# A change to a kernel

A Trainium2 kernel in raw Bass. Each change is traced through the code before it is run; then its result is given, and at the end why.

## The inputs

From the reference program:

~~~python
D_MODEL = 1024
BATCH = 1
SEQ = 256
DEPTH = 1
DEC_BATCH = 1
DEC_SEQ = 256
PAST_LEN = 128
PLE_DIM = 256
EPS = 1e-6
CONV_K = 4
SSD_HEADS = 16
SSD_HEAD_DIM = 64
SSD_INNER = SSD_HEADS * SSD_HEAD_DIM
SSD_GROUPS = 4
SSD_STATE = 128
SSD_XBC = SSD_INNER + 2 * SSD_GROUPS * SSD_STATE
SSD_CHUNK = 128
GDN_HEADS = 8
GDN_HEAD_DIM = 128
GDN_INNER = GDN_HEADS * GDN_HEAD_DIM
GDN_CHUNK = 64
PEER_HEADS = 8
PEER_KEYS = 128
PEER_EXPERTS = PEER_KEYS * PEER_KEYS
PEER_QDIM = 256
PEER_TOPK = 16
PEER_BLOCK = 128
IN_SIZES = (SSD_INNER, SSD_XBC, 2 * SSD_HEADS, 3 * GDN_INNER, GDN_INNER, 2 * GDN_HEADS, 2 * GDN_HEADS, D_MODEL, D_MODEL)
IN_COLS = sum(IN_SIZES)
IN_SPLITS = tuple(int(s) for s in np.cumsum(IN_SIZES)[:-1])
kernel_name = 'hybrid_bissd_bigdn_peer_encoder'
~~~

The reference program's inputs, by name, type and shape:

~~~text
x_prompt: float32 [1, 256, 1024]
x_sample: float32 [1, 256, 1024]
p_prompt: float32 [1, 1, 256, 256]
p_sample: float32 [1, 1, 256, 256]
norm_mix: float32 [1, 1024]
w_in: float32 [1, 1024, 9280]
ssd_conv_w: float32 [1, 4, 2048]
ssd_conv_b: float32 [1, 2048]
ssd_a_log: float32 [1, 2, 16]
ssd_dt_bias: float32 [1, 2, 16]
ssd_d: float32 [1, 16]
ssd_norm: float32 [1, 1024]
w_ssd_out: float32 [1, 1024, 1024]
gdn_conv_w: float32 [1, 4, 3072]
gdn_a_log: float32 [1, 2, 8]
gdn_dt_bias: float32 [1, 2, 8]
gdn_norm: float32 [1, 128]
w_gdn_out: float32 [1, 1024, 1024]
w_out: float32 [1, 1024, 1024]
norm_ffn: float32 [1, 1024]
peer_query: float32 [1, 1024, 2048]
peer_keys: float32 [1, 8, 2, 128, 128]
expert_u: float32 [1, 16384, 1024]
expert_v: float32 [1, 16384, 1024]
norm_ple: float32 [1, 1024]
w_ple_gate: float32 [1, 1024, 1024]
w_ple_proj: float32 [1, 256, 1024]
norm_final: float32 [1024]
~~~

## The kernel

This version passes the check below. Parts that the changes do not touch are left out, as marked.

~~~python
import collections
import numpy as np
import concourse.bass as bass
from concourse import mybir
from concourse.alu_op_type import AluOpType as ALU
ACT = mybir.ActivationFunctionType
AX = mybir.AxisListType
F32 = mybir.dt.float32
F32R = mybir.dt.float32r
U32 = mybir.dt.uint32
P = 128
SEQS = 2
L = 256
T = SEQS * L
TT = T // P
TS = L // P
D = 1024
KT = D // P
PLE = 256
EPS = 1e-6
SSD_H, SSD_P, SSD_G, SSD_N = 16, 64, 4, 128
SSD_R = SSD_H // SSD_G
GDN_H, GDN_D = 8, 128
PEER_H, PEER_K, TOPK = 8, 128, 16
NHZ = 2 * PEER_H
HK = PEER_H * TOPK
CW = 512
N_CONV = (SSD_H * SSD_P + 2 * SSD_G * SSD_N + 3 * GDN_H * GDN_D) // P
NEG = -3.0e38
DENSE = 3
# ... lines 31 to 38 left out
COL_SSDN = COL_PLE + KT
COL_GDNN = COL_SSDN + KT
# ... lines 41 to 54 left out
class Steps:
    def __init__(self, eng, sem):
        self.eng, self.sem, self.base, self.k, self.i, self.per = eng, sem, 0, 0, None, 0
# ... lines 58 to 71 left out
class Region:
    def __init__(self, nc, start, end):
        self.nc, self.at, self.end = nc, start, end
    def take(self, name, shape, dt=F32):
        size = 4 * int(np.prod(shape[1:]))
        size += -size % 32
        assert self.at + size <= self.end, (name, self.at + size - self.end)
        t = self.nc.alloc_sbuf_tensor_at(f"{name}_sb", shape, dt, offset=self.at)
        self.at += size
        return t
def bits32(x):
    return x.bitcast(F32)
class M:
    pass
KB = 1024
AT_XT, AT_OG, AT_CH, AT_WORK, AT_END = 57.25, 73.25, 89.25, 169.25, 222.5
AT_SCORES = 57.25
KB_DOWN = 56
# ... lines 90 to 93 left out
def build(nc, ins, outs):
    m = M()
    m.ins, m.outs, m.sems = ins, outs, []
    base = nc.sbuf_base + -nc.sbuf_base % 64
    def sem(name):
        m.sems.append(nc.alloc_semaphore(name=name))
        return m.sems[-1]
    def region(start, end):
        return Region(nc, base + int(start * KB), base + int(end * KB))
    m.sem, m.region = sem, region
    m.held = {e.engine: nc.alloc_semaphore(name=n) for e, n in ((nc.scalar, "act_passed_a_wait"), (nc.gpsimd, "pool_passed_a_wait"), (nc.vector, "dve_passed_a_wait"))}
    r = region(0, AT_XT)
    m.sq = r.take("squares", [P, len(SQUARES), P])
# ... lines 107 to 111 left out
    m.h_region = lambda: Region(nc, h_at, h_at + 16 * KB)
# ... lines 113 to 118 left out
    m.ps = nc.alloc_psum_tensor("ps", [P, 8, CW], F32)
    m.gate_pre = nc.dram_tensor("gate_pre", (SIDE, P, T), F32, kind="Internal").ap()
    m.sum_rows = nc.dram_tensor("decay_sum_rows", (2 * SSD_H, T), F32, kind="Internal").ap()
    m.gain_row = nc.dram_tensor("ple_gain_row", (1, D), F32, kind="Internal").ap()
    m.g_dense = nc.dram_tensor("g_dense", (PEER_K, P, TD), F32, kind="Internal").ap()
# ... lines 124 to 132 left out
        last = pe.matmul(out, al, bh, start=False, stop=k == n - 1)
    return last
def sq(m, name):
    return m.sq[:, SQUARES.index(name), :]
# ... lines 137 to 143 left out
class NormT:
    def __init__(self, nc, m, region, tag, col):
        self.nc, self.m, self.col = nc, m, col
        self.xs = region.take(f"{tag}_scaled", [P, TT, D])
        (self.sq_done, self.ms_done, self.root_done, self.vec, self.scaled, self.turned, self.high_done, self.out_done) = (
            m.sem(f"{tag}_{x}") for x in ("squares_done", "mean_done", "root_done", "vector_steps", "scaled_done", "turned",
                                          "high_done", "low_done"))
    def act(self, act, ready=lambda tt: None, between=lambda: None):
# ... lines 152 to 159 left out
        for kt in range(KT):
            act.wait_ge(self.turned, kt + 1)
            act.activation(m.nh[:, kt, :], m.ps[:, kt, :], ACT.Copy,
                           scale=m.colp[:, self.col + kt:self.col + kt + 1]).then_inc(self.high_done, 1)
    def dve(self, dve):
# ... lines 165 to 172 left out
        for kt in range(KT):
            dve.wait_ge(self.high_done, kt + 1)
            dve.scalar_tensor_tensor(m.nl[:, kt, :], m.ps[:, kt, :], m.colp[:, self.col + kt:self.col + kt + 1],
                                     bits32(m.nh[:, kt, :]), ALU.mult, ALU.subtract).then_inc(self.out_done, 1)
    def pe(self, pe):
        m = self.m
        for tt in range(TT):
            pe.wait_ge(self.scaled, tt + 1)
            for kt in range(KT):
                last = pe.transpose(m.ps[:, kt, tt * P:(tt + 1) * P], self.xs[:, tt, kt * P:(kt + 1) * P], sq(m, "eye"))
                if tt == TT - 1:
                    last.then_inc(self.turned, 1)
class NormTiles(NormT):
    def act(self, act, ready=lambda tt: None, between=lambda: None):
# ... lines 187 to 200 left out
        for kt in range(KT):
            act.wait_ge(self.turned, kt + 1)
            act.activation(m.nh[:, kt, :], m.ps[:, kt, :], ACT.Copy,
                           scale=m.colp[:, self.col + kt:self.col + kt + 1]).then_inc(self.high_done, 1)
    def dve(self, dve, ready=lambda: None):
# ... lines 206 to 209 left out
        def scale(tt):
# ... lines 211 to 215 left out
        for tt in range(1, TT):
            mean(tt)
            scale(tt - 1)
        scale(TT - 1)
        ready()
        for kt in range(KT):
            dve.wait_ge(self.high_done, kt + 1)
            dve.scalar_tensor_tensor(m.nl[:, kt, :], m.ps[:, kt, :], m.colp[:, self.col + kt:self.col + kt + 1],
                                     bits32(m.nh[:, kt, :]), ALU.mult, ALU.subtract).then_inc(self.out_done, 1)
def mixer_stages(nc, m):
    m.xt = m.region(AT_XT, AT_OG).take("ssd_tokens", [P, TT, D])
    at = lambda tile, name, dt: m.region(AT_CH + 2 * tile, AT_CH + 2 * tile + 8).take(f"first_{name}", [P, KT // 2, CW], dt)
    m.first_w, m.first_low, m.first_high = at(CH_K, "weights", F32), at(CH_K, "low", F32R), at(CH_Q, "high", F32R)
    m.og = m.region(AT_OG, AT_CH).take("gdn_tokens", [P, TT, D])
    m.ch = m.region(AT_CH, AT_WORK).take("channels", [P, N_CONV, T])
    r = m.region(AT_END - 4.25, AT_END)
    m.small = r.take("small", [P, TT, 64])
    m.decay = r.take("decay", [P, TT, 48])
    m.edk = r.take("gdn_decays", [P, 4, TT, 16])
    m.ned = r.take("gdn_neg_decay", [P, 2, TT, 16])
    m.sums = r.take("ssd_decay_sums", [P, TT, 2 * SSD_H])
    m.reach = r.take("ssd_reach", [P, TT, SSD_H])
    m.kept = r.take("ssd_kept", [P, TT, SSD_H])
# ... lines 239 to 243 left out
CH_X, CH_K, CH_V, CH_Q, CH_B, CH_C = 0, 8, 16, 24, 32, 36
def project_stage(nc, m):
# ... lines 246 to 248 left out
    x_in = [m.sem(f"tokens{tt}_loaded") for tt in range(TT)]
# ... lines 250 to 253 left out
    NH = GDN_H
# ... lines 255 to 280 left out
    high, low = m.sem("w_high_done"), m.sem("w_low_done")
    prod, taps0, conv, active = m.sem("channels_product"), m.sem("centre_tap"), m.sem("other_taps"), m.sem("channels_active")
    dve_s, gate_steps, act_small, dve_small = (m.sem(x) for x in ("conv_dve_steps", "small_dve_steps", "small_act", "small_dve"))
    exped, gate_out = m.sem("small_exps"), m.sem("gdn_decay_products")
    small_prod, small_out = m.sem("small_product"), m.sem("small_copied")
    small_staged, small_turned = m.sem("small_staged"), m.sem("small_turned")
    squared, summed, rooted, inverted, spread, scaled = (
# ... lines 288 to 293 stand in the diff
    HALF = KT // 2
    def laid(t):
        return t if t < CH_K else t + 16 if t < CH_V else t + 16 if t < CH_Q else t - 8 if t < CH_B else t - 24
    def tap(t, k):
        return par[:, laid(t), k:k + 1]
    def weights_of(c):
        return m.ins["w_conv"][laid(2 * c) // 2].rearrange("p (k n) -> p k n", n=CC)
    def turns_behind(t):
        for n, first in enumerate((CH_X + 6, CH_V + 6, CH_V + 14)):
# ... lines 303 to 305 left out
    def turn(g):
        n, r = divmod(g, 8)
        half, tt = divmod(r, TT)
# ... lines 309 to 321 left out
    with nc.Block() as block:
        @block.sync
        def _(sp):
            def tokens(tt):
                x = m.ins["x_prompt"] if tt < TS else m.ins["x_sample"]
                sp.dma_start(m.h[:, tt, :], x[0, (tt % TS) * P:(tt % TS + 1) * P, :]).then_inc(x_in[tt], 16)
            def load(c):
                sp.dma_start(w[:, c % 2, :, :], weights_of(c)).then_inc(w_in[c % 2], 16)
# ... lines 330 to 332 left out
            sp.dma_start(m.sq[:, 0, :], sq_src[:, 0, :]).then_inc(eye_in, 16)
            sp.dma_start(m.colp[:, :], m.ins["column_params"]).then_inc(col_in, 16)
# ... lines 335 to 339 left out
            sp.dma_start(ws[:, :, :], m.ins["w_small"].rearrange("p (k n) -> p k n", n=64)).then_inc(ws_in, 16)
            load(1)
            sp.dma_start(m.rowp[:, :], m.ins["row_params"].broadcast_to([P, ROWS])).then_inc(const_in, 16)
            sp.dma_start(m.sq[:, 1:len(SQUARES), :], sq_src[:, 1:len(SQUARES), :]).then_inc(const_in, 16)
            sp.wait_ge(part_low, 2)
            load(2)
            for c in range(3, CHUNKS):
                sp.wait_ge(low, c - 2)
                load(c)
                if c == 14:
# ... lines 350 to 355 stand in the diff
            pool.memset(strip[:, :], 0.0).then_inc(zeroed, 1)
            pool.wait_ge(zeroed, 1)
            pool.memset(strip[:, NH - 1:NH], 1.0).then_inc(made, 1)
            for h in range(2):
                ks = slice(h * HALF, (h + 1) * HALF)
                pool.wait_ge(part_high, h + 1)
                pool.tensor_tensor(wl[:, 0, ks, :], w[:, 0, ks, :], bits32(wh[:, 0, ks, :]), ALU.subtract).then_inc(part_low, 1)
            pool.wait_ge(small_high, 1)
            pool.tensor_tensor(wsl[:, :, :], ws[:, :, :], bits32(wsh[:, :, :]), ALU.subtract).then_inc(small_low, 1)
            for c in range(1, CHUNKS):
                pool.wait_ge(high, c)
                pool.tensor_tensor(wl[:, c % 2, :, :], w[:, c % 2, :, :], bits32(wh[:, c % 2, :, :]), ALU.subtract).then_inc(low, 1)
# ... lines 368 to 373 stand in the diff
                j = (t // 2) % 2
                f = slice((t % 2) * P, (t % 2 + 1) * P)
                if t >= 2 and t % 2 == 0:
                    pe.wait_ge(low, t // 2)
# ... lines 378 to 381 left out
            def first(k):
# ... lines 383 to 385 left out
            def spreads(t):
                for n in spreads_behind(t):
# ... lines 388 to 394 left out
                    for last, part in enumerate((norms_h, norms_l)):
                        ins = pe.matmul(m.ps[:, spread_bank(n), :], rows[:, n % NH, :], part[:, :], start=last == 0, stop=last == 1)
                    ins.then_inc(spread, 1)
            pe.wait_ge(eye_in, 16)
            norm.pe(pe)
            for t in range(N_CONV):
# ... lines 401 to 420 left out
                if t == DECAYS_AT:
# ... lines 422 to 424 left out
                    for n, mask in enumerate(("le", "ge", "gt", "lt")):
                        part = g[:, :, 1:3, :] if n % 2 else g[:, :, 0:3:2, :]
# ... lines 427 to 436 left out
                for g in turns_behind(t):
                    base, _, half, tt = turn(g)
# ... lines 439 to 452 left out
        def _(act):
# ... lines 454 to 472 left out
            def copies(t):
                for g in turns_behind(t):
                    if g % 2 == 0:
                        _, out, half, tt = turn(g)
                        act.wait_ge(turned, g + 1)
                        act.activation(out[:, tt, half * CW:(half + 1) * CW], m.ps[:, 6, :], ACT.Copy).then_inc(copied[0], 1)
# ... lines 479 to 481 left out
            act.activation(wsh[:, :, :], ws[:, :, :], ACT.Copy).then_inc(small_high, 1)
            for t in range(N_CONV):
                if t:
                    copies(t - 1)
                if t == 2:
                    act.wait_ge(small_prod, 1)
                    act.activation(small_t[:, :], m.ps[0:64, 6, :], ACT.Copy).then_inc(small_staged, 1)
                if t == 3:
                    act.wait_ge(small_turned, 1)
                    act.activation(m.small[:, :, :], m.ps[:, 7, 0:TT * 64].rearrange("p (t n) -> p t n", n=64),
                                   ACT.Copy).then_inc(small_out, 1)
                act.wait_ge(prod, t + 1)
                act.activation(m.ch[:, t, :], m.ps[:, t % BANKS, :], ACT.Identity, bias=tap(t, 4), scale=tap(t, 2)).then_inc(taps0, 1)
# ... lines 495 to 505 left out
                for n in range(2):
# ... lines 507 to 509 left out
                    if t == NORMS_AT[n] + 1:
                        act.wait_ge(inverted, n + 1)
                        act.activation(norms_h[:, :], norms[:, :], ACT.Copy).then_inc(split_h, 1)
                if t == DECAYS_AT + 1:
                    act.wait_ge(gate_out, 1)
                    sums = m.ps[:, 5, :].rearrange("p (n t a c) -> p n t a c", n=4, t=TT, a=2)
                    for n in range(2):
                        act.activation(m.sums[:, :, n * SSD_H:(n + 1) * SSD_H], sums[:, n, :, 0, :], ACT.Copy)
                    for c in range(TS):
                        act.activation(m.reach[:, c:TT:TS, :], sums[:, 2 + c, c:TT:TS, 0, :], ACT.Exp)
                        act.activation(m.kept[:, c:TT:TS, :], sums[:, 1 - c, c:TT:TS, 0, :], ACT.Exp)
                    act.activation(m.edk[:, :, :, :], sums[:, :, :, 1, :], ACT.Exp).then_inc(act_small, 1)
                if t == ROWS_AT:
                    act.wait_ge(rows_turned, 1)
# ... lines 524 to 529 stand in the diff
            bias = m.rowp[:, ROW_BIAS:ROW_BIAS + 48].unsqueeze(1).broadcast_to([P, TT, 48])
            z, nz, e, s, q = (tmp[:, n, :, :] for n in range(5))
            def gates_first():
                dve.wait_ge(small_out, 1)
                dve.wait_ge(const_in, 32)
                sm.done(dve.tensor_tensor(z, m.small[:, :, 0:48], bias, ALU.add))
# ... lines 536 to 553 left out
            def copies(t):
                for g in turns_behind(t):
                    if g % 2 == 1:
                        _, out, half, tt = turn(g)
                        dve.wait_ge(turned, g + 1)
                        dve.tensor_copy(out[:, tt, half * CW:(half + 1) * CW], m.ps[:, 7, :]).then_inc(copied[1], 1)
            def scale(n):
# ... lines 561 to 565 left out
            for t in range(N_CONV):
# ... lines 567 to 570 left out
                for n in range(2):
# ... lines 572 to 574 left out
                    if t == NORMS_AT[n] + 2:
                        dve.wait_ge(split_h, n + 1)
                        dve.tensor_tensor(norms_l[:, :], norms[:, :], bits32(norms_h[:, :]), ALU.subtract).then_inc(split_l, 1)
# ... lines 578 to 583 left out
                if t == ROWS_AT + 2:
                    dve.wait_ge(rows_turned, 1)
                    forward, backward = m.sums[:, :, 0:SSD_H], m.sums[:, :, SSD_H:2 * SSD_H]
# ... lines 587 to 595 left out
                for n, (k, lo, hi) in enumerate(((0, 2, 0), (1, 1, 0), (3, 0, 1))):
                    yy = y[:, :, lo:L - hi]
                    xx = x[:, :, 0:L - lo] if lo else x[:, :, hi:L]
                    op = dve.scalar_tensor_tensor(yy, xx, tap(t, k), yy, ALU.mult, ALU.add)
                    if n < 2:
                        st.done(op)
                    else:
                        op.then_inc(conv, 1)
            copies(N_CONV - 1)
# ... lines 605 to 615 stand in the diff
        self.wh, self.wl = ([slots[b % len(slots)][part] for b in range(self.PER)] for part in range(2))
        self.out = r.take(f"{tag}_gate_out", [P, T])
        self.loaded, self.high_done, self.low_done, self.filled, self.copied, self.stored = (
            m.sem(f"{tag}_gate_{x}") for x in ("loaded", "high_done", "low_done", "product", "copied", "stored"))
    def sp(self, sp, beside=lambda q: None):
# ... lines 621 to 631 stand in the diff
                load(q + 1)
            sp.wait_ge(self.copied, q + 2)
            sp.dma_start(self.m.gate_pre[self.first + q], self.out[:, :]).then_inc(self.stored, 16)
            beside(q)
        sp.wait_ge(self.stored, 16 * (n + 1))
    def high(self, act, i, b):
        hold(act, self.m, self.loaded, i * (16 * self.PER) + 16 * (b + 1))
        if not self.two:
            hold(act, self.m, self.filled, i * self.PER + (b + 1))
        elif i or b:
            act.wait_ge(self.filled, i * self.PER + b)
        act.activation(self.wh[b][:, :, :], self.w[:, :, :], ACT.Copy).then_inc(self.high_done, 1)
    def low(self, dve, i, b):
        dve.wait_ge(self.high_done, i * self.PER + (b + 1))
        dve.tensor_tensor(self.wl[b][:, :, :], self.w[:, :, :], bits32(self.wh[b][:, :, :]), ALU.subtract).then_inc(self.low_done, 1)
    def copy(self, act, i, b):
        hold(act, self.m, self.filled, i * self.PER + (b + 2))
        hold(act, self.m, self.stored, i * (16 * self.PER) + 16 * (b + 1))
        act.activation(self.out[:, :], self.m.ps[:, 7, :], ACT.Copy).then_inc(self.copied, 1)
    def pe(self, pe, i, b, first, last):
        m = self.m
        if first == 0:
            pe.wait_ge(self.low_done, i * self.PER + (b + 1))
            pe.wait_ge(self.copied, i * self.PER + (b + 1))
        for n in range(first, last):
            k, part = divmod(n, 3)
            ins = pe.matmul(m.ps[:, 7, :], (self.wl if part == 2 else self.wh)[b][:, k, :], (m.nl if part == 1 else m.nh)[:, k, :],
                            start=n == 0, stop=n == 3 * KT - 1)
        if last == 3 * KT:
            ins.then_inc(self.filled, 1)
def ssd_stage(nc, m):
    regions = [m.region(AT_OG, AT_CH), m.region(AT_WORK, AT_END - 4.25)]
    per = lambda name, shape: [regions[1].take(f"{name}{s}", shape) for s in range(SEQS)]
    sems = lambda name: [m.sem(f"ssd_{name}{s}") for s in range(SEQS)]
    sum_rows = [regions[0].take(f"decay_rows{s}", [P, 2, SSD_R, L]) for s in range(SEQS)]
    e, mix = per("decay_between", [P, TS, SSD_R, P]), per("mix", [P, TS, SSD_R, P])
    sc, bt = per("masked_scores", [P, 2, TS, P]), per("b_tokens", [P, TS, P])
    xw, xd, state, y = (per(name, [P, TS, SSD_R * SSD_P]) for name in ("x_weighed", "x_skip", "state", "y_far"))
    (rows_in, scored, b_turned, b_copied, masked, limited, decayed, scaled, mixed, x_done, skip_done, state_done, state_copied,
     far_done, far_scaled, y_done, y_taken, out_done) = (
        sems(x) for x in ("rows_loaded", "scored", "b_turned", "b_copied", "scores_masked", "limited", "decayed",
# ... lines 673 to 684 stand in the diff
    by_head = lambda x: x.rearrange("p t (h c) -> p t h c", c=SSD_P)
    with nc.Block() as block:
        @block.sync
        def _(sp):
            rows = m.sum_rows.rearrange("(d h) t -> d h t", d=2)
            def load(g, s):
                for d in range(2):
                    src = rows[d, heads(g), s * L:(s + 1) * L].unsqueeze(0).broadcast_to([P, SSD_R, L])
                    sp.dma_start(sum_rows[s][:, d, :, :], src).then_inc(rows_in[s], 16)
# ... lines 694 to 698 left out
            for g, s in UNITS[:SEQS]:
                load(g, s)
            side.sp(sp, beside)
        @block.scalar
        def _(act):
            def turned(g, s):
                act.wait_ge(b_turned[s], g + 1)
                if g:
                    act.wait_ge(state_done[s], g)
# ... lines 708 to 719 stand in the diff
                for t in range(TS):
                    for h in range(SSD_R):
                        col = g * SSD_R + h
                        last = act.activation(e[s][:, t, h, :], e[s][:, t, h, :], ACT.Exp, bias=m.sums[:, TS * s + t, col:col + 1])
                last.then_inc(decayed[s], 1)
            def states(g, s):
# ... lines 726 to 745 stand in the diff
        def _(pool):
            def tokens(g, s):
                x = by_head(x_of(g, s))
                if g:
                    pool.wait_ge(state_done[s], g)
                reach = m.reach[:, TS * s:TS * s + TS, heads(g)].unsqueeze(3).broadcast_to([P, TS, SSD_R, SSD_P])
                pool.tensor_tensor(by_head(xw[s][:, :, :]), x, reach, ALU.mult).then_inc(x_done[s], 1)
                skip = m.rowp[:, ROW_D + g * SSD_R:ROW_D + (g + 1) * SSD_R].unsqueeze(1).unsqueeze(3)
# ... lines 754 to 761 stand in the diff
                    side.low(pool, *UNITS[i + 1])
                pool.wait_ge(skip_done[s], g + 1)
                pool.wait_ge(y_taken[s], g + 1)
                pool.tensor_tensor(x_of(g, s), y[s][:, :, :], xd[s][:, :, :], ALU.add).then_inc(out_done[s], 1)
# ... lines 766 to 804 stand in the diff
            begin(0, 0)
# ... lines 806 to 827 stand in the diff
                dve.wait_ge(rows_in[s], 32 * (g + 1))
                for t in range(TS):
                    for h in range(SSD_R):
                        col = SSD_H + g * SSD_R + h
                        forward, backward = (sum_rows[s][:, d, h, t * P:(t + 1) * P] for d in range(2))
# ... lines 833 to 868 stand in the diff
    TRIPS = GDN_H // HEADS
    lanes = [(hh, s) for hh in range(HEADS) for s in range(SEQS)]
    U = range(len(lanes))
    spare = m.region(AT_CH + 2 * CH_B, AT_CH + 2 * N_CONV)
    work = m.region(AT_WORK, AT_END - 4.25)
    def per(name, shape):
        size = 4 * int(np.prod(shape[1:]))
        return [(spare if spare.at + size <= spare.end else work).take(f"gdn_{name}{u}", shape) for u in U]
# ... lines 877 to 879 left out
    steps, e, at, qk = (per(x, [P, 4, P]) for x in ("steps", "decay", "a_t", "qk"))
# ... lines 881 to 887 left out
     masked, qk_copied, p_done, split_done, u_done, vn_done, kd_done, s_done, s_copied, ks_done, z_done, w_done, o_done, out_done) = (
# ... lines 889 to 902 left out
    side = SideGates(m, "gdn", KT)
    AHEAD = 21
    WEIGHED_AT = (1, 3, 4, 5)
    first = (0, 3)
    second = (1, 2)
    pair = lambda x: x.unsqueeze(1).broadcast_to([P, TS, P])
    level = lambda b: pair(sq(m, f"lvl{b}").bitcast(U32))
    with nc.Block() as block:
        @block.sync
        def _(sp):
            sp.dma_start(halves[:, :, :], m.ins["halves"].rearrange("p (n c) -> p n c", c=P)).then_inc(halves_in, 16)
            sp.wait_ge(nought_made, 1)
            def clear(q):
                sp.dma_start(m.g_dense[q * CLEAR:(q + 1) * CLEAR].rearrange("j i t -> i j t"),
                             nought[:, :].unsqueeze(1).broadcast_to([P, CLEAR, TD])).then_inc(cleared, 16)
# ... lines 918 to 930 left out
        def _(act):
            act.sem_inc(side.copied, 1)
            with act.Fori(0, TRIPS) as i:
# ... lines 934 to 950 left out
                for u in U:
                    hh, s = lanes[u]
                    for n, it in enumerate(first):
                        t = TS * s + it % 2
                        scale = m.edk[:, 2 + n, t, bass.ds(i * HEADS + (hh + n * GDN_H), 1)]
# ... lines 956 to 993 left out
                        last = pool.tensor_tensor(steps[u][:, 2 * d:2 * d + 2, :], g, pair(sq(m, "ge" if d else "le")), ALU.mult)
# ... lines 995 to 997 left out
                    pool.tensor_tensor(items(qk[u]), items(e[u]), sq_pair(m, "le", 2), ALU.mult).then_inc(masked[u], 1)
# ... lines 999 to 1007 left out
                    pool.tensor_tensor(invt[u][:, 2:4, :], invs[u][:, :, :], pair(sq(m, "ge")), ALU.mult).then_inc(split_done[u], 1)
# ... lines 1009 to 1016 left out
                dve.tensor_tensor(invt[u][:, 0:2, :], invs[u][:, :, :], pair(sq(m, "le")), ALU.mult).then_inc(split_done[u], 1)
# ... lines 1018 to 1051 left out
                dve.tensor_tensor(invt[LAST][:, 2:4, :], invs[LAST][:, :, :], pair(sq(m, "ge")), ALU.mult).then_inc(split_done[LAST], 1)
# ... lines 1053 to 1163 left out
class Stream:
    def __init__(self, m, raw, split, tag, chunks, first=None):
        self.m, self.chunks, self.first, self.ready = m, chunks, first, 1 if first else 0
        self.w = raw.take(f"{tag}_slots", [P, 2, KT // 2, CW])
        self.wh = split.take(f"{tag}_high", [P, 2, KT // 2, CW], F32R)
        self.wl = split.take(f"{tag}_low", [P, 2, KT // 2, CW], F32R)
        self.loaded = [m.sem(f"{tag}_slot{j}_loaded") for j in range(2)]
        self.high_done, self.low_done, self.used, self.prod = (m.sem(f"{tag}_{x}") for x in ("high", "low", "first_half_used", "products"))
    def sp(self, sp, others=lambda n: None):
        for n in range(2 * len(self.chunks)):
            others(n)
            j, half = n % 2, KT // 2 * CW
# ... lines 1176 to 1181 left out
    def high(self, act, n):
        if n < self.ready or n >= 2 * len(self.chunks):
            return
        j, pair = n % 2, n // 2
        act.wait_ge(self.loaded[j], 16 * (pair + 1 - (0 if j else self.ready)))
        if n >= 2 + self.ready:
            act.wait_ge(self.prod if j else self.used, 4 * pair if j else pair)
        act.activation(self.wh[:, j, :, :], self.w[:, j, :, :], ACT.Copy).then_inc(self.high_done, 1)
    def low(self, eng, n):
        j = n % 2
        eng.wait_ge(self.high_done, n + 1 - self.ready)
        eng.tensor_tensor(self.wl[:, j, :, :], self.w[:, j, :, :], bits32(self.wh[:, j, :, :]),
                          ALU.subtract).then_inc(self.low_done, 1)
# ... lines 1195 to 1203 left out
    def pe(self, pe, pair, banks, free, x, token_major, ready=lambda kt: None):
        m = self.m
        for j in range(2):
            n_half = 2 * pair + j
            wh, wl = [y[:, j, :, :] for y in (self.wh, self.wl)] if n_half >= self.ready else self.first
            if n_half >= self.ready:
                pe.wait_ge(self.low_done, n_half + 1 - self.ready)
            for f in range(4):
                if j == 0:
                    free(f)
                c = slice(f * P, (f + 1) * P)
                for k in range(KT // 2):
                    kt = j * (KT // 2) + k
                    if f == 0:
                        ready(kt)
                    if token_major:
                        a, b = [y[:, kt, c] for y in x], [w[:, k, :] for w in (wh, wl)]
                    else:
                        a, b = [w[:, k, c] for w in (wh, wl)], [y[:, kt, :] for y in x]
                    for n, (u, v) in enumerate(((0, 0), (0, 1), (1, 0))):
                        last = pe.matmul(m.ps[:, banks + f, :], a[u], b[v], start=kt == 0 and n == 0,
                                         stop=kt == KT - 1 and n == 2)
                if j:
                    last.then_inc(self.prod, 1)
            if j == 0:
                last.then_inc(self.used, 1)
# ... lines 1230 to 1246 left out
    gate_in, h_in = [m.sem(f"merge_gate{k}_loaded") for k in range(2)], m.sem("merge_tokens_loaded")
# ... lines 1248 to 1250 left out
    (silu, gated, squared, reduced, meaned, rooted, dve_s, scaled, turned, t_high, t_out, sig, mixed, m_high, m_low, added) = (
        m.sem(f"merge_{x}") for x in ("silu", "z_multiplied", "squared", "reduced", "meaned", "rooted", "dve_steps", "scaled",
                                      "turned", "turned_high", "turned_low", "gate_sigmoid", "mixed", "merged_high",
                                      "merged_low", "added"))
# ... lines 1255 to 1400 left out
def expert_stages(nc, m):
    g_dense = m.g_dense
    a_dense = nc.dram_tensor("a_dense", (PEER_K, P, T), F32, kind="Internal").ap()
    m.scores = m.region(AT_SCORES, AT_SCORES + 32).take("key_scores", [P, TT, NHZ, PEER_K])
# ... lines 1405 to 1448 left out
    def pe(self, pe, merge):
        m = self.m
        def turn(tt, kt):
            return pe.transpose(m.ps[:, kt, tt * P:(tt + 1) * P], self.xs[:, tt, kt * P:(kt + 1) * P], sq(m, "eye"))
        for half in range(2):
            for tt in range(TT - 1):
                if half:
                    pe.wait_ge(merge.added, 2 * TT)
                else:
                    pe.wait_ge(merge.added, TT)
                pe.wait_ge(self.scaled, 2 * tt + 2)
                for kt in range(half * KT // 2, (half + 1) * KT // 2):
                    turn(tt, kt)
        for kt in range(KT):
            pe.wait_ge(self.scaled, 2 * (TT - 1) + 1 + kt // (KT // 2))
            turn(TT - 1, kt).then_inc(self.turned, 1)
class Query:
    def __init__(self, nc, m, merge):
        self.m, self.merge = m, merge
        weights, r = m.region(AT_SCORES + 32, AT_SCORES + 32 + 3 * 16), m.region(AT_END - KB_DOWN, AT_END)
        self.stream = Stream(m, weights, weights, "query", [m.ins["peer_query"][n] for n in range(4)])
        self.norm = FfnNorm(nc, m, m.region(AT_SCORES + 32 + 3 * 16, AT_END), "ffn_norm", COL_FFN)
        self.qT = r.take("queries", [P, NHZ, T])
        self.keys = r.take("keys", [P, NHZ, PEER_K])
        self.q_out, self.scored, self.keys_in = (m.sem(f"query_{x}") for x in ("copied", "scored", "keys_in"))
        self.out_dve, self.out_act = m.sem("query_first_scores_out"), m.sem("query_other_scores_out")
# ... lines 1475 to 1489 left out
    def pe(self, pe):
        m, norm = self.m, self.norm
        norm.pe(pe, self.merge)
        normed = lambda k: pe.wait_ge(norm.out_done, k + 1)
        for p in range(4):
            def free(f):
                if p < 2:
                    normed(4 * p + f)
                else:
                    pe.wait_ge(self.q_out, 4 * (p - 2) + f + 1)
            self.stream.pe(pe, p, 4 * (p % 2), free, (m.nh, m.nl), False, lambda kt: p or normed(kt))
        pe.wait_ge(self.keys_in, 16)
        pe.wait_ge(self.q_out, NHZ)
        for g in range(4 * TT):
            if g >= 8:
                self.bank_free(pe, g - 8)
            for a in range(4):
                hz = 4 * (g % 4) + a
                last = pe.matmul(m.ps[:, g % 8, a * P:(a + 1) * P], self.qT[:, hz, (g // 4) * P:(g // 4 + 1) * P], self.keys[:, hz, :],
                                 start=True, stop=True)
            last.then_inc(self.scored, 1)
# ... lines 1511 to 1537 left out
def up_stage(nc, m, g_dense, a_dense, down, opening, merge):
# ... lines 1539 to 1542 left out
    UNIT = 2
    UNITS = PEER_H // UNIT
# ... lines 1545 to 1552 left out
    HEADS = [(tt, h) for tt, h0, h1 in ORDER if tt < DENSE for h in range(h0, h1)]
    PLACED = {head: n + 1 for n, head in enumerate(HEADS)}
    r = m.region(AT_SCORES + 32, AT_END - KB_DOWN)
    take = lambda name, shape, dt=F32: r.take(f"up_{name}", shape, dt)
# ... lines 1557 to 1560 left out
    best, pos, part = take("best", [P, PEER_H, TOPK]), take("pos", [P, PEER_H, TOPK], U32), take("part", [P, HK], U32)
# ... lines 1562 to 1565 left out
    sem = lambda name: m.sem(f"up_{name}")
# ... lines 1567 to 1570 left out
    high, low, prod, gelu = sem("u_high_done"), sem("u_low_done"), sem("products"), sem("gelu_done")
# ... lines 1572 to 1682 left out
        def load(j):
            sp.dma_start(u[:, j % RING, :, :].rearrange("p k i -> p (k i)"), eu[j]).then_inc(u_in[j % RING], 16)
# ... lines 1685 to 1777 left out
    def __init__(self, down, vh, vl, wh, wl, v_high, v_low, weighed, w_high, w_low):
        self.v, self.a, self.g, self.vh, self.vl, self.wh, self.wl = (
            x[:, 0, :, :] if n < 3 else x[0] for n, x in enumerate((down.v, down.a, down.g, vh, vl, wh, wl)))
        self.v_in, self.a_in, self.g_in = down.v_in[0], down.a_in[0], down.g_in[0]
        self.v_high, self.v_low, self.weighed, self.w_high, self.w_low = v_high, v_low, weighed, w_high, w_low
# ... lines 1783 to 1792 left out
    def weigh(self, dve):
        dve.wait_ge(self.a_in, 16)
        dve.wait_ge(self.g_in, 16)
        for j in range(DOWN_J):
            dve.tensor_tensor(self.a[:, j, :], self.a[:, j, :], self.g[:, j, :], ALU.mult).then_inc(self.weighed, 1)
# ... lines 1798 to 1802 left out
    def __init__(self, nc, m, g_dense, a_dense):
        r = m.region(AT_END - KB_DOWN, AT_END)
        self.v = r.take("down_v", [P, 2, DOWN_J, D])
        self.a, self.g = (r.take(f"down_{x}", [P, 2, DOWN_J, TD]) for x in ("gelu", "gates"))
        self.v_in, self.a_in, self.g_in = ([nc.alloc_semaphore(name=f"down_{x}{b}_loaded") for b in range(2)] for x in "vag")
        self.ev = m.ins["expert_v"].rearrange("p (j n) -> p j n", n=D)
        self.ad, self.gd = (x.rearrange("j i t -> i j t") for x in (a_dense, g_dense))
# ... lines 1810 to 1816 left out
def down_stage(nc, m, down, g_dense, a_dense):
    KP = PLE // P
    JB = DOWN_J
# ... lines 1820 to 1822 left out
    take = lambda name, shape, dt=F32: r.take(f"down_{name}", shape, dt)
# ... lines 1824 to 1843 left out
    sem = lambda name: m.sem(f"down_{name}")
# ... lines 1845 to 1847 left out
     meaned, rooted, y_done, stored, p_in, gain_in, dve_s) = (
# ... lines 1849 to 1852 left out
        sem(x) for x in ("products", "weighed", "w_high_done", "w_low_done", "v_high_done", "v_low_done",
                         "picked_weights_done", "rows_taken", "odd_zeroed"))
# ... lines 1855 to 2217 left out
    chunk = lambda w: np.ascontiguousarray(w.reshape(w.shape[0] // P, P, w.shape[1] // CW, CW).transpose(2, 1, 0, 3)
                                           .reshape(w.shape[1] // CW, P, -1))
    cols = lambda v: v.reshape(-1, P).T
    w = f["w_in"][0]
    at = np.cumsum([0, 1024, 2048, 32, 3072, 1024, 16, 16, 1024, 1024])
    part = lambda n: w[:, at[n]:at[n + 1]]
    conv_w = np.concatenate([part(1), part(3)], axis=1)
    gates = np.concatenate([part(0), part(7), part(4), part(8)], axis=1)
    small = np.concatenate([part(2), part(5), part(6)], axis=1)
# ... lines 2227 to 2253 left out
    ins = {k: nc.dram_tensor(k, a.shape, F32, kind="ExternalInput").ap() for k, a in arrays.items()}
# ... lines 2255 to 2264 left out
~~~

## The check

Each version is built for the chip and then run in the instruction-level simulator with its race detector on. The run must end, and the outputs must be finite and agree with the reference within bounds. A version can fail by a data race, a semaphore race, a deadlock, NaN or inf, wrong values, a read of memory that it has not written, or a refusal by the build. The simulator fills memory that was never written with NaN and refuses most reads of bytes that still belong to an earlier tile.

## Change 1, to the kernel above

~~~diff
--- before.py
+++ after.py
@@ -288,6 +288,10 @@
         m.sem(x) for x in ("qk_squared", "qk_summed", "qk_rooted", "qk_inverted", "qk_spread", "qk_scaled"))
     split_h, split_l = m.sem("norms_high_done"), m.sem("norms_low_done")
     made, zeroed = m.sem("selectors_made"), m.sem("strip_zeroed")
+    beside_gate = m.h_region()
+    gate_w = beside_gate.take("first_gate_w", [P, KT, P])
+    gate_high, gate_low = (beside_gate.take(f"first_gate_{x}", [P, KT, P], F32R) for x in ("high", "low"))
+    gate_in, gate_split = m.sem("first_gate_loaded"), m.sem("first_gate_high")
     rows_turned, rows_copied, rows_stored = (m.sem(f"sum_rows_{x}") for x in ("turned", "copied", "stored"))
     turned, copied = m.sem("turned"), [m.sem(f"turned_copied_{x}") for x in ("act", "dve")]
     par = m.colp[:, COL_CONV:COL_MIX].rearrange("p (c k) -> p c k", k=5)
@@ -350,6 +354,7 @@
                     sp.wait_ge(rows_copied, 1)
                     sp.dma_start(m.sum_rows, sum_rows[:, :]).then_inc(rows_stored, 16)
             sp.wait_ge(rows_stored, 16)
+            sp.dma_start(gate_w[:, :, :], first_gate_weights(m)).then_inc(gate_in, 16)
         @block.gpsimd
         def _(pool):
             pool.memset(m.eps[:, :], EPS)
@@ -368,6 +373,8 @@
                 if c == 4:
                     pool.wait_ge(eye_in, 16)
                     pool.tensor_copy(rows[:, :, :], sq(m, "eye")[:, 0:NH].unsqueeze(2).broadcast_to([P, NH, P])).then_inc(made, 1)
+            pool.wait_ge(gate_split, 1)
+            pool.tensor_tensor(gate_low[:, :, :], gate_w[:, :, :], bits32(gate_high[:, :, :]), ALU.subtract)
         @block.tensor
         def _(pe):
             def tile_product(t, ready=lambda k: None):
@@ -524,6 +531,8 @@
                     act.activation(sum_rows[:, :], m.ps[0:2 * SSD_H, 6, :], ACT.Copy).then_inc(rows_copied, 1)
             silu(N_CONV - 1)
             copies(N_CONV - 1)
+            act.wait_ge(gate_in, 16)
+            act.activation(gate_high[:, :, :], gate_w[:, :, :], ACT.Copy).then_inc(gate_split, 1)
         @block.vector
         def _(dve):
             st, sm = Steps(dve, dve_s), Steps(dve, gate_steps)
@@ -605,11 +614,17 @@
             for t in (N_CONV - 1, N_CONV):
                 for n in spreads_behind(t):
                     scale(n)
+def gate_weights(m, n):
+    chunk, f = divmod(n, 4)
+    a, half = divmod(chunk, 2)
+    return m.ins["w_gates"][4 * a + 2 + half].rearrange("p (k n) -> p k n", n=CW)[:, :, f * P:(f + 1) * P]
+def first_gate_weights(m):
+    return gate_weights(m, 0)
 class SideGates:
     PER = 2
     TRIPS = 4
-    def __init__(self, m, tag, first, second=None):
-        self.m, self.first, self.two = m, first, second is not None
+    def __init__(self, m, tag, first, second=None, laid=False):
+        self.m, self.first, self.two, self.laid = m, first, second is not None, laid
         r = m.h_region()
         self.w = r.take(f"{tag}_gate_w", [P, KT, P])
         slots = [[x.take(f"{tag}_gate_{part}{n}", [P, KT, P], F32R) for part in ("high", "low")] for n, x in enumerate((r, second)) if x]
@@ -621,11 +636,11 @@
         n = self.PER * self.TRIPS
         sp.sem_inc(self.stored, 16)
         def load(q):
-            chunk, f = divmod(self.first + q, 4)
-            a, half = divmod(chunk, 2)
-            src = self.m.ins["w_gates"][4 * a + 2 + half].rearrange("p (k n) -> p k n", n=CW)[:, :, f * P:(f + 1) * P]
-            sp.dma_start(self.w[:, :, :], src).then_inc(self.loaded, 16)
-        load(0)
+            sp.dma_start(self.w[:, :, :], gate_weights(self.m, self.first + q)).then_inc(self.loaded, 16)
+        if self.laid:
+            sp.sem_inc(self.loaded, 16)
+        else:
+            load(0)
         for q in range(n):
             if q + 1 < n:
                 sp.wait_ge(self.low_done, q + 1)
@@ -673,12 +688,13 @@
                           "backward_scaled", "mixed", "x_weighed", "x_skip", "state_done", "state_copied", "far_done", "far_scaled",
                           "y_done", "y_taken", "out_done"))
     dve_s = m.sem("ssd_dve_steps")
-    side = SideGates(m, "ssd", 0, regions[1])
+    side = SideGates(m, "ssd", 0, regions[1], True)
     UNITS = [(g, s) for g in range(SSD_G) for s in range(SEQS)]
-    scores = lambda s: m.ps[:, s, 0:TS * P].rearrange("p (t n) -> p t n", t=TS)
-    turns = m.ps[:, 6, 0:TS * P].rearrange("p (t n) -> p t n", t=TS)
-    near = lambda s: m.ps[:, 2 + s, :]
-    far = lambda s: m.ps[:, 4 + s, :].rearrange("p (t n) -> p t n", t=TS)
+    scores = m.ps[:, 0, 0:TS * P].rearrange("p (t n) -> p t n", t=TS)
+    turns = m.ps[:, 1, 0:TS * P].rearrange("p (t n) -> p t n", t=TS)
+    far, near = (m.ps[:, n, :].rearrange("p (t n) -> p t n", t=TS) for n in (2, 3))
+    weights = m.ps[:, 4:4 + TS, :].rearrange("p t (h n) -> p t h n", h=SSD_R)
+    before = lambda g, s: (1 - s, g + s)
     heads = lambda g: slice(g * SSD_R, (g + 1) * SSD_R)
     WIDE = SSD_R * SSD_P
     x_of = lambda g, s: m.xt[:, TS * s:TS * s + TS, g * WIDE:(g + 1) * WIDE]
@@ -708,12 +724,12 @@
                 act.activation(bt[s][:, :, :], turns, ACT.Copy).then_inc(b_copied[s], 1)
             def backward(g, s):
                 act.wait_ge(masked[s], g + 1)
-                if g:
-                    act.wait_ge(y_done[s], g)
+                if g or s:
+                    act.wait_ge(mixed[before(g, s)[0]], before(g, s)[1])
                 for t in range(TS):
                     for h in range(SSD_R):
                         col = SSD_H + g * SSD_R + h
-                        last = act.activation(mix[s][:, t, h, :], sc[s][:, 1, t, :], ACT.Copy, scale=m.small[:, TS * s + t, col:col + 1])
+                        last = act.activation(weights[:, t, h, :], sc[s][:, 1, t, :], ACT.Copy, scale=m.small[:, TS * s + t, col:col + 1])
                 last.then_inc(scaled[s], 1)
             def decays(g, s):
                 act.wait_ge(limited[s], g + 1)
@@ -726,20 +742,24 @@
                 act.wait_ge(state_done[s], g + 1)
                 if g:
                     act.wait_ge(far_done[s], g)
-                act.activation(state[s][:, :, :], far(s), ACT.Copy).then_inc(state_copied[s], 1)
+                act.activation(state[s][:, :, :], far, ACT.Copy).then_inc(state_copied[s], 1)
             act.sem_inc(side.copied, 1)
+            act.sem_inc(side.high_done, 1)
             turned(0, 0)
             backward(0, 0)
-            side.high(act, 0, 0)
-            decays(0, 0)
             for i, (g, s) in enumerate(UNITS):
                 following = UNITS[i + 1] if i + 1 < len(UNITS) else None
                 if following:
                     turned(*following)
-                    backward(*following)
                     side.high(act, *following)
                 states(g, s)
-                side.copy(act, g, s)
+                if i == 0:
+                    side.copy(act, g, s)
+                    decays(g, s)
+                if following:
+                    backward(*following)
+                if i:
+                    side.copy(act, g, s)
                 if following:
                     decays(*following)
         @block.gpsimd
@@ -754,8 +774,8 @@
                 if g:
                     pool.wait_ge(out_done[s], g)
                 pool.tensor_tensor(by_head(xd[s][:, :, :]), x, skip.broadcast_to([P, TS, SSD_R, SSD_P]), ALU.mult).then_inc(skip_done[s], 1)
+            pool.sem_inc(side.low_done, 1)
             tokens(0, 0)
-            side.low(pool, 0, 0)
             for i, (g, s) in enumerate(UNITS):
                 if i + 1 < len(UNITS):
                     tokens(*UNITS[i + 1])
@@ -766,39 +786,38 @@
         @block.tensor
         def _(pe):
             def begin(g, s):
-                if g:
-                    pe.wait_ge(masked[s], g)
+                if g or s:
+                    pe.wait_ge(masked[before(g, s)[0]], before(g, s)[1])
                 tokens = [slice(s * L + t * P, s * L + (t + 1) * P) for t in range(TS)]
                 for t in range(TS):
-                    last = pe.matmul(scores(s)[:, t, :], m.ch[:, g + CH_B, tokens[t]], m.ch[:, g + CH_C, tokens[t]], start=True, stop=True)
+                    last = pe.matmul(scores[:, t, :], m.ch[:, g + CH_B, tokens[t]], m.ch[:, g + CH_C, tokens[t]], start=True, stop=True)
                 last.then_inc(scored[s], 1)
                 if g or s:
-                    pe.wait_ge(b_copied[1 - s], g + s)
+                    pe.wait_ge(b_copied[before(g, s)[0]], before(g, s)[1])
                 for t in range(TS):
                     last = pe.transpose(turns[:, t, :], m.ch[:, g + CH_B, tokens[t]], sq(m, "eye"))
                 last.then_inc(b_turned[s], 1)
             def states(g, s):
                 pe.wait_ge(b_copied[s], g + 1)
                 pe.wait_ge(x_done[s], g + 1)
-                if g:
-                    pe.wait_ge(far_scaled[s], g)
+                if g or s:
+                    pe.wait_ge(far_scaled[before(g, s)[0]], before(g, s)[1])
                 for t in range(TS):
-                    last = pe.matmul(far(s)[:, t, :], bt[s][:, t, :], xw[s][:, t, :], start=True, stop=True)
+                    last = pe.matmul(far[:, t, :], bt[s][:, t, :], xw[s][:, t, :], start=True, stop=True)
                 last.then_inc(state_done[s], 1)
             def carried(g, s):
                 pe.wait_ge(state_copied[s], g + 1)
                 for t in range(TS):
-                    last = pe.matmul(far(s)[:, t, :], m.ch[:, g + CH_C, s * L + t * P:s * L + (t + 1) * P], state[s][:, 1 - t, :],
+                    last = pe.matmul(far[:, t, :], m.ch[:, g + CH_C, s * L + t * P:s * L + (t + 1) * P], state[s][:, 1 - t, :],
                                      start=True, stop=True)
                 last.then_inc(far_done[s], 1)
             def within(g, s):
                 pe.wait_ge(mixed[s], g + 1)
-                if g:
-                    pe.wait_ge(y_taken[s], g)
+                if g or s:
+                    pe.wait_ge(y_taken[before(g, s)[0]], before(g, s)[1])
                 for t in range(TS):
                     for h in range(SSD_R):
-                        at = (t * SSD_R + h) * SSD_P
-                        last = pe.matmul(near(s)[:, at:at + SSD_P], mix[s][:, t, h, :], x_of(g, s)[:, t, h * SSD_P:(h + 1) * SSD_P],
+                        last = pe.matmul(near[:, t, h * SSD_P:(h + 1) * SSD_P], mix[s][:, t, h, :], x_of(g, s)[:, t, h * SSD_P:(h + 1) * SSD_P],
                                          start=True, stop=True)
                 last.then_inc(y_done[s], 1)
             pe.sem_inc(side.filled, 1)
@@ -806,22 +825,24 @@
             for i, (g, s) in enumerate(UNITS):
                 if i + 1 < len(UNITS):
                     begin(*UNITS[i + 1])
+                side.pe(pe, g, s, 0, 12)
+                if i == 1:
+                    within(*UNITS[0])
                 if i:
-                    side.pe(pe, g, s, 0, 12)
-                states(g, s)
+                    states(g, s)
+                side.pe(pe, g, s, 12, 24)
+                if i == 0:
+                    states(g, s)
+                carried(g, s)
                 if i:
-                    side.pe(pe, g, s, 12, 24)
-                carried(g, s)
-                if i == 0:
-                    side.pe(pe, g, s, 0, 24)
-                within(g, s)
+                    within(g, s)
         @block.vector
         def _(dve):
             st = Steps(dve, dve_s)
             def masks(g, s):
                 dve.wait_ge(scored[s], g + 1)
                 for d in range(2):
-                    last = dve.tensor_tensor(sc[s][:, d, :, :], scores(s), sq(m, "ge" if d else "le").unsqueeze(1).broadcast_to([P, TS, P]),
+                    last = dve.tensor_tensor(sc[s][:, d, :, :], scores, sq(m, "ge" if d else "le").unsqueeze(1).broadcast_to([P, TS, P]),
                                              ALU.mult)
                 last.then_inc(masked[s], 1)
             def limits(g, s):
@@ -833,36 +854,42 @@
                         last = dve.scalar_tensor_tensor(e[s][:, t, h, :], backward, m.sums[:, TS * s + t, col:col + 1], forward,
                                                         ALU.subtract, ALU.min)
                 last.then_inc(limited[s], 1)
-            def mixes(g, s):
+            def weigh(g, s):
                 dve.wait_ge(scaled[s], g + 1)
                 for t in range(TS):
                     for h in range(SSD_R):
                         col = g * SSD_R + h
-                        last = dve.scalar_tensor_tensor(mix[s][:, t, h, :], sc[s][:, 0, t, :], m.small[:, TS * s + t, col:col + 1],
-                                                        mix[s][:, t, h, :], ALU.mult, ALU.add)
+                        last = dve.scalar_tensor_tensor(weights[:, t, h, :], sc[s][:, 0, t, :], m.small[:, TS * s + t, col:col + 1],
+                                                        weights[:, t, h, :], ALU.mult, ALU.add)
                 st.done(last)
+            def mixes(g, s):
                 dve.wait_ge(decayed[s], g + 1)
-                dve.tensor_tensor(mix[s][:, :, :, :], mix[s][:, :, :, :], e[s][:, :, :, :], ALU.mult).then_inc(mixed[s], 1)
-            def finish(g, s):
+                dve.tensor_tensor(mix[s][:, :, :, :], weights, e[s][:, :, :, :], ALU.mult).then_inc(mixed[s], 1)
+            def take_far(g, s):
                 dve.wait_ge(far_done[s], g + 1)
                 if g:
                     dve.wait_ge(out_done[s], g)
                 kept = m.kept[:, TS * s:TS * s + TS, heads(g)].unsqueeze(3).broadcast_to([P, TS, SSD_R, SSD_P])
-                last = dve.tensor_tensor(by_head(y[s][:, :, :]), by_head(far(s)), kept, ALU.mult)
-                last.then_inc(far_scaled[s], 1)
+                dve.tensor_tensor(by_head(y[s][:, :, :]), by_head(far), kept, ALU.mult).then_inc(far_scaled[s], 1)
+            def take_near(g, s):
                 dve.wait_ge(far_scaled[s], g + 1)
                 dve.wait_ge(y_done[s], g + 1)
-                dve.tensor_tensor(y[s][:, :, :], near(s).rearrange("p (t n) -> p t n", t=TS), y[s][:, :, :], ALU.add).then_inc(y_taken[s], 1)
+                dve.tensor_tensor(y[s][:, :, :], near, y[s][:, :, :], ALU.add).then_inc(y_taken[s], 1)
             masks(0, 0)
             limits(0, 0)
             for i, (g, s) in enumerate(UNITS):
                 following = UNITS[i + 1] if i + 1 < len(UNITS) else None
                 if following:
                     masks(*following)
+                weigh(g, s)
+                if i == 0:
+                    take_far(g, s)
                 mixes(g, s)
                 if following:
                     limits(*following)
-                finish(g, s)
+                if i:
+                    take_far(g, s)
+                take_near(g, s)
 def gdn_stage(nc, m):
     NL = len(LEVELS)
     HEADS = 2
~~~

### Trace

1. The hunks, in order.
- `project_stage`: takes `first_gate_w`, `first_gate_high` and `first_gate_low` from `m.h_region()`, and adds semaphores `gate_in` and `gate_split`.
- SP tail: a DMA into `gate_w`, `gate_in` +16.
- Pool tail: the subtraction into `gate_low`, with no increment.
- ACT tail: the copy into `gate_high`, `gate_split` +1.
- `gate_weights` and `first_gate_weights` are factored out; `SideGates` gets a `laid` flag, and SP increments `loaded` by 16 in place of `load(0)`.
- `ssd_stage` PSUM: scores bank 0, turns 1, far 2, near 3, weights 4 and 5; `before` names the previous unit.
- ACT `backward` writes PSUM `weights`; `side.high(act, 0, 0)` is replaced by a `sem_inc`; decays and copies are reordered.
- Pool: `low(0, 0)` is replaced by a `sem_inc`.
- PE: waits go through `before`; `within(0, 0)` moves into trip 1.
- DVE: `mixes` splits into `weigh` and `mixes`, and `finish` into `take_far` and `take_near`.

2. Project tail, order. SP runs `sp.wait_ge(rows_stored, 16)` and then the load. `rows_stored` follows `rows_copied`, which ACT raises at `ROWS_AT`, after the norm has read `m.h`. ACT waits `gate_in` 16, copies, and raises `gate_split`; Pool waits 1 and subtracts. The last Pool write has no semaphore. Within this block nobody reads it; the consumer is in the next `nc.Block()`, whose boundary already carries other final writes, such as ACT's last `silu(N_CONV - 1)`. Whether left-out lines 255-280 use the h region is not visible.

3. Sizes. Each gate tile is 8·128·4 = 4096 bytes per partition, so three take 12 KiB of 16 KiB. The placement is w at +0, high at +4096, low at +8192. `SideGates` takes `ssd_gate_w`, then `high0`, then `low0` from a fresh `m.h_region()`. The offsets coincide and both split dtypes are F32R. The weights also match: `gate_weights(m, 0)` gives chunk 0, index 2, columns 0:128, as the old `load(0)` did.

4. Side semaphore counts. ACT, Pool and SP give `high_done` 1, `low_done` 1 and `loaded` 16 at the start. SP at q = 0 waits `low_done` 1 and loads unit 1, so `loaded` reaches 32. `high(act, 0, 1)` holds for 32 and waits `filled` 1, which PE's `sem_inc` gives. `low(pool, 0, 1)` waits `high_done` 2. PE for (0, 0) waits `low_done` 1 and `copied` 1. A middle unit (1, 0) needs `loaded` 48, `filled` 2, `low_done` 3 and `copied` 3, each raised by the unit before. At the end q = 7 waits `copied` 9, that is 1 plus 8 copies. The counts close.

5. `before(g, s) = (1 - s, g + s)`: unit (0, 1) waits on index 0 for 1; (1, 0) on index 1 for 1; (3, 1) on index 0 for 4. Each is exactly the preceding unit.

6. PSUM banks. Can two engines meet in one bank?
- Bank 0: PE writes after `masked` of the previous unit; DVE reads after `scored`.
- Bank 1: PE waits the previous `b_copied`; ACT reads after `b_turned`.
- Bank 2: PE states, ACT copy, PE carried after `state_copied`, DVE `take_far`; the next states wait the previous `far_scaled`.
- Bank 3: PE waits the previous `y_taken`.
- Banks 4 and 5: ACT waits the previous `mixed`, DVE waits `scaled`, and `mixes` raises `mixed` last.
- Bank 7 keeps the `filled` and `copied` pair.
All are closed by semaphores. Writes to banks 4 and 5 are fp32. Each DVE operation takes only one PSUM tensor (`scores`, `weights`, `far` or `near`), as the Trainium skill's PSUM page requires.

7. SBUF reuse. `mix[s]` is now first written by DVE; did PE finish reading the old one? `take_near(g - 1, s)` waited `y_done[s]` ≥ g earlier on DVE. `sc[s]` is rewritten by `masks`; ACT's read ended before `scaled[s]`, which the earlier `weigh` waited for. `y[s]` is rewritten after `out_done[s]`. `e[s]` is rewritten after the earlier `mixes`. The read of `weights` in `mixes` sits behind `st.done(last)`; its body is left out, though the old code leaned on it in the same place.

8. Deadlock, trip 0. ACT: `turned(0,0)`, `backward(0,0)` (`masked[0]` 1), `turned(0,1)`, `high(0,1)`, `states(0,0)`, `copy(0,0)` (`filled` 2), `decays(0,0)`, `backward(0,1)` (`mixed[0]` 1). PE: begin twice, 24 side matmuls so `filled` is 2, `states(0,0)`, `carried(0,0)`. DVE: `masks(0,1)`, `weigh(0,0)`, `take_far(0,0)` after `far_done[0]`, `mixes(0,0)` after ACT's `decays(0,0)`, `limits(0,1)`, then `take_near(0,0)` waiting `y_done[0]`. PE reaches that in trip 1 after `begin(1,0)` and the first 12 side matmuls, which need `copied` 2 from `copy(0,0)`. No cycle.

9. Trip 1. PE `states(0,1)` needs `far_scaled[0]` 1, already given. ACT `backward(1,0)` needs `mixed[1]` 1; DVE gives that after `decayed[1]`, which ACT raised at the end of trip 0. `copy(0,1)` needs `filled` 3, issued by PE before `carried(0,1)`. `take_near(0,1)` needs `within(0,1)`, which needs `mixed[1]` and `y_taken[0]`. A middle unit repeats this. In trip 7 ACT only does states and copy, and `scaled[1]` 4 came in trip 6. No hang appears, apart from left-out `beside`, which does not change.

10. Ownership of the first gate's split. PE's first side matmul reads `(self.wl if part == 2 else self.wh)[b][:, k, :]` with b = 0. Those tensors are `ssd_gate_high0` and `ssd_gate_low0`, taken by `r = m.h_region()` inside `SideGates`. Who writes them before this read? `high(act, 0, 0)` and `low(pool, 0, 0)` are removed, and the first remaining writers of slot 0 are `high(act, 1, 0)` and `low(pool, 1, 0)`. The bytes were written as `first_gate_high` and `first_gate_low`, different tensors made by another `take` in another stage. The constructor receives only `laid=True`, not the tiles.

11. Does the equal address close that? On the chip it would: the values and dtype are right. The check, however, "refuses most reads of bytes that still belong to an earlier tile", and these bytes last belonged to `first_gate_high`. No write under the new name comes between. The printed passing code hands such data across as the objects themselves: `Stream` keeps `first` and reads `else self.first`, and the `down` tiles are likewise passed in. Nothing printed is a precedent for reading another tile's contents by address. This read therefore meets the refusal on every schedule, at k = 0 of unit (0, 0).

12. Weighing. Banks, counts, reuse and queue orders close, and the arithmetic is unchanged. What remains is the handover by address in step 10, certain on any schedule if ownership goes by tensor, as the check is worded. If it went by bytes alone, the version would likely pass. The forecast is a refused read of `ssd_gate_high0`, whose bytes still belong to the project stage's tile.

Verdict before the run: it reads memory that it has not written, or goes out of bounds (chance of passing: 40 in 100).

### Result

The version read memory that it had not written, or went out of bounds.

~~~text
RuntimeError: Attempt to read data for sbuf tensor ssd_gate_high0_sb_2321 (id: 68) accessed memory that's potentially conflicting with
  - first_gate_high_sb_90 (line 79, 
~~~

## Trying a fix

Step 10 already found this fault. `ssd_gate_high0_sb_2321` (id 68) is the tile PE reads there, and `first_gate_high_sb_90` holds its bytes. Line 79 belongs to the latter's entry, where the message is cut. `ssd_gate_low0` has the same slip against `first_gate_low`. A repair can hand over the tiles themselves.

~~~diff
--- before.py
+++ after.py
@@ -292,4 +292,5 @@
     gate_w = beside_gate.take("first_gate_w", [P, KT, P])
     gate_high, gate_low = (beside_gate.take(f"first_gate_{x}", [P, KT, P], F32R) for x in ("high", "low"))
+    m.first_gate = (beside_gate, gate_w, gate_high, gate_low)
     gate_in, gate_split = m.sem("first_gate_loaded"), m.sem("first_gate_high")
     rows_turned, rows_copied, rows_stored = (m.sem(f"sum_rows_{x}") for x in ("turned", "copied", "stored"))
@@ -626,7 +627,11 @@
     def __init__(self, m, tag, first, second=None, laid=False):
         self.m, self.first, self.two, self.laid = m, first, second is not None, laid
-        r = m.h_region()
-        self.w = r.take(f"{tag}_gate_w", [P, KT, P])
-        slots = [[x.take(f"{tag}_gate_{part}{n}", [P, KT, P], F32R) for part in ("high", "low")] for n, x in enumerate((r, second)) if x]
+        if laid:
+            r, self.w, *split = m.first_gate
+        else:
+            r, split = m.h_region(), None
+            self.w = r.take(f"{tag}_gate_w", [P, KT, P])
+        slots = [split if split and n == 0 else [x.take(f"{tag}_gate_{part}{n}", [P, KT, P], F32R) for part in ("high", "low")]
+                 for n, x in enumerate((r, second)) if x]
         self.wh, self.wl = ([slots[b % len(slots)][part] for b in range(self.PER)] for part in range(2))
         self.out = r.take(f"{tag}_gate_out", [P, T])
~~~

PE now reads slot 0 through the tensors that ACT and Pool wrote, and later trips rewrite those same tensors. The region object travels with them, so `out` still starts at 12 KiB and ends at 14 of 16 KiB. No semaphore count changes. The remaining risk is a fault that the early stop hid: the unsignalled Pool write of `gate_low` across the block boundary, or the new PSUM order. Both look closed, so passing is likely. Chance of passing: 84 in 100.

The patched version passed the check.

The passing run confirms that reading through the writer's own tensors satisfies the check, and that no second fault was hidden there. The patched version was not run on a chip. The patch only quiets the check: instructions, addresses and waits are the same as before, so nothing of the change is given up and no order is added. `gate_low`'s last Pool write still has no increment and rests on the block boundary.

## Why change 1 failed

The deciding rule is the check's own: most reads of bytes that still belong to an earlier tile are refused, this matmul's among them. Before the change `side.high(act, 0, 0)` and `side.low(pool, 0, 0)` wrote slot 0 under the names that PE reads, so ownership had passed before the read.

Only the checker objects: address, F32R dtype, column slice and contents already matched, so a chip would likely read the intended weights.

The trace in hindsight. Steps 10 and 11 decided it: equal addresses do not transfer ownership. Step 4 is false in "each raised by the unit before" for one count: `filled` 2 comes from (0, 0), two units before (1, 0). `copied` 3 comes from (0, 1), and `low(pool, 1, 0)` and the load of q = 2, which give `low_done` 3 and `loaded` 48, are issued in the trip of (0, 1). The counts still close. The result settles step 12's doubt: ownership goes by tensor, not by bytes. Step 2 leaned on left-out lines for the last reads of `m.h`, and step 7 on the left-out body of `st.done`. The patched version keeps the PSUM layout and orders of steps 6 to 9 and passes.

To carry over. When a change moves the filling of a buffer to an earlier stage, check that the later reader uses the same tile object as the writer, or that the reader's own tile is written before the read; two `take` calls that land on the same offset are different tensors to this check.
